# A change to a kernel

A Trainium2 kernel in raw Bass. Each change is traced through the code before it is run; then its result is given, and at the end why.

## The inputs

From the reference program:

~~~python
D_MODEL = 2048
BATCH = 1
SEQ = 256
DEPTH = 1
DEC_BATCH = 8
DEC_SEQ = 4
PAST_LEN = 2048
PAGE_SIZE = 128
A_HEADS = 8
A_DK = 128
A_DV = 128
A_KEY_WIDTH = A_HEADS * A_DK
A_WIDTH = A_HEADS * A_DV
HGRN_CHUNK = 64
B_HEADS = 16
B_KV_HEADS = 4
B_GROUP = B_HEADS // B_KV_HEADS
B_HD = 64
B_WIDTH = B_HEADS * B_HD
B_KV_WIDTH = B_KV_HEADS * B_HD
WINDOW = 128
ATTN_SCALE = 1.0 / math.sqrt(B_HD)
NEG_LOGIT = -1e30
LB_FLOOR = 1e-20
N_BUCKETS = 32
MAX_DISTANCE = 128
MIX_WIDTH = A_WIDTH + B_WIDTH
SPLIT_POINTS = (A_KEY_WIDTH,
                2 * A_KEY_WIDTH,
                2 * A_KEY_WIDTH + A_WIDTH,
                2 * A_KEY_WIDTH + 2 * A_WIDTH,
                2 * A_KEY_WIDTH + 2 * A_WIDTH + B_WIDTH,
                2 * A_KEY_WIDTH + 2 * A_WIDTH + B_WIDTH + B_KV_WIDTH)
IN_WIDTH = 2 * A_KEY_WIDTH + 2 * A_WIDTH + B_WIDTH + 2 * B_KV_WIDTH
D_FF = ((8 * D_MODEL // 3 + 255) // 256) * 256
RMS_EPS = 1e-6
_drawn_inputs = setup_inputs
def setup_inputs(seed: int = 0) -> dict:
    key = jax.random.key(seed)
    ks = jax.random.split(key, 20)
    w = min(WINDOW, PAST_LEN)
    def nrm(k, shape, scale):
        return scale * jax.random.normal(k, shape, jnp.float32)
    return {
        'x_prompt': nrm(ks[0], (BATCH, SEQ, D_MODEL), 1.0),
        'x_sample': nrm(ks[1], (DEC_BATCH, DEC_SEQ, D_MODEL), 1.0),
        'cache_k': nrm(ks[2], (DEPTH, DEC_BATCH, w, B_KV_HEADS, B_HD), 1.0),
        'cache_v': nrm(ks[3], (DEPTH, DEC_BATCH, w, B_KV_HEADS, B_HD), 1.0),
        'state_hgrn': nrm(ks[4], (DEPTH, DEC_BATCH, A_HEADS, A_DK, A_DV), 0.5),
        'norm_mix': 1.0 + nrm(ks[5], (DEPTH, D_MODEL), 0.02),
        'w_in': nrm(ks[6], (DEPTH, D_MODEL, IN_WIDTH), D_MODEL ** -0.5),
        'lower_bounds': 1.0 + nrm(ks[7], (DEPTH, A_KEY_WIDTH), 0.1),
        'hgrn_norm': 1.0 + nrm(ks[8], (DEPTH, A_DV), 0.02),
        'q_norm': 1.0 + nrm(ks[9], (DEPTH, B_HD), 0.02),
        'k_norm': 1.0 + nrm(ks[10], (DEPTH, B_HD), 0.02),
        'attn_sinks': nrm(ks[11], (DEPTH, B_HEADS), 0.5),
        'rel_bias_table': nrm(ks[12], (N_BUCKETS, B_HEADS), 0.5),
        'w_out': nrm(ks[13], (DEPTH, MIX_WIDTH, D_MODEL), MIX_WIDTH ** -0.5),
        'norm_ffn': 1.0 + nrm(ks[14], (DEPTH, D_MODEL), 0.02),
        'w_gate': nrm(ks[15], (DEPTH, D_MODEL, D_FF), D_MODEL ** -0.5),
        'w_up': nrm(ks[16], (DEPTH, D_MODEL, D_FF), D_MODEL ** -0.5),
        'w_down': nrm(ks[17], (DEPTH, D_FF, D_MODEL), D_FF ** -0.5),
    }
def setup_inputs(seed=0):
    import zlib
    import numpy as np
    out = dict(_drawn_inputs(seed))
    spreads = {}
    factors = {'hgrn_norm': 6.212, 'q_norm': 26.227, 'attn_sinks': 82.73, 'norm_ffn': 4.018}
    for name, (base, spread) in spreads.items():
        noise = np.random.default_rng([zlib.crc32(name.encode()), seed]).standard_normal(out[name].shape)
        drawn = base * np.exp(spread * noise) if base else spread * noise
        out[name] = __import__('jax').numpy.asarray(drawn.astype(out[name].dtype))
    for name, factor in factors.items():
        out[name] = (out[name] * factor).astype(out[name].dtype)
    return out
~~~

## The kernel

This version passes the check below. Parts that the changes do not touch are left out, as marked.

~~~python
import math
from contextlib import ExitStack
import numpy as np
import concourse.bass as bass
from concourse import mybir
F32 = mybir.dt.float32
F32R = mybir.dt.float32r
U8 = mybir.dt.uint8
ALU = mybir.AluOpType
ACT = mybir.ActivationFunctionType
AX = mybir.AxisListType
P = 128
D = 2048
KD = D // P
TP = 256
NB, LB = 8, 4
TS = NB * LB
T = TP + TS
NTT = 3
AH = 8
BH, KVH, G, HD = 16, 4, 4, 64
# ... lines 22 to 61 left out
def constants():
    ident = np.eye(P, dtype=np.float32)
# ... lines 64 to 68 left out
    own[np.arange(TS), np.arange(TS) // LB] = 1
    small = np.concatenate([ident, pair_win, whole_win, own], axis=1)
# ... lines 71 to 86 left out
def layer_kernel(nc, x_prompt, x_sample, cache_k, cache_v, state_hgrn, norm_mix, w_in, lower_bounds, hgrn_norm,
# ... lines 88 to 95 left out
    x_spill = nc.dram_tensor("x_spill", (P, KD * T), F32).ap()
    bias_rows = nc.dram_tensor("bias_rows", (BH, P, 384), F32).ap()
    with ExitStack() as ctx:
        def sb(name, shape, dt=F32):
            return ctx.enter_context(nc.sbuf_tensor(name, shape, dt))
        def sem(name):
            return ctx.enter_context(nc.semaphore(name))
# ... lines 103 to 105 left out
        act_h = sb("act_h", [P, KD, T], F32R)
        act_l = sb("act_l", [P, KD, T], F32R)
        mix_h = sb("mix_h", [P, 8, T], F32R)
        mix_l = sb("mix_l", [P, 8, T], F32R)
        reg_x = sb("reg_x", [P, KD * T])
        reg_qkf = sb("reg_qkf", [P, 3 * 8 * T])
        reg_g = sb("reg_g", [P, 8, T])
        reg_v = sb("reg_v", [P, 3072])
        reg_a = sb("reg_a", [P, 3072])
        reg_t = sb("reg_t", [P, 2016])
        small = sb("small", [P, 264])
        masks = sb("masks", [P, len(LEVELS) * P], U8)
        gains = sb("gains", [P, 2, KD])
# ... lines 119 to 122 left out
        ones = sb("ones", [P, P])
        ident = small[:, 0:128]
        pair_win = small[:, 128:192]
        whole_win = small[:, 192:256]
        own = small[0:TS, 256:264]
        xT = reg_x[:, :].rearrange("p (k t) -> p k t", k=KD)
        xtok = reg_qkf[:, 0:NTT * D].rearrange("p (j d) -> p j d", j=NTT)
        q_a = reg_qkf[:, 0:8 * T].rearrange("p (h t) -> p h t", h=AH)
# ... lines 131 to 136 stand in the diff
        scores = reg_a[:, 0:2048].rearrange("p (n h s) -> p n h s", n=2, h=G)
        bias_buf = [reg_a[:, 2048:3072].rearrange("p (h s) -> p h s", h=G),
                    reg_x[:, 0:1024].rearrange("p (h s) -> p h s", h=G)]
        probs_t = reg_x[:, 1024:2048].rearrange("p (b h t) -> p b h t", b=2, h=G)
        v_cache = reg_x[:, 2048:4096].rearrange("p (b c) -> p b c", b=NB)
        k_tok = reg_x[:, 4096:4608].rearrange("p (j c) -> p j c", j=2)
        NK = WIN + TS
        s_scores = reg_a[:, 0:NB * NK].rearrange("p (b s) -> p b s", b=NB)
        s_bias_new = reg_a[:, 1280:1536].rearrange("p (b s) -> p b s", b=NB)
        k_cache = [reg_a[:, 1536:2048].rearrange("p (n c) -> p n c", n=2),
                   reg_t[:, 576:1088].rearrange("p (n c) -> p n c", n=2)]
# ... lines 148 to 150 left out
        s_new_t = reg_t[0:TS, 576:1600].rearrange("p (b m) -> p b m", b=NB)
        s_out = reg_x[:, 640:896].rearrange("p (m t) -> p m t", m=8)
        s_bias = reg_t[:, 1600:1732]
        s_st = reg_t[:, 1732:1772].rearrange("p (n b) -> p n b", n=5)
        norm_rows = reg_t[0:32, 1152:1440]
# ... lines 156 to 160 left out
        masks_f = reg_v[:, 0:len(LEVELS) * P]
        v_a = reg_v[:, :].rearrange("p (j c) -> p j c", j=NTT)
        a_own = reg_a[:, 0:2048].rearrange("p (h j t) -> p h j t", h=AH, j=2)
        a_cross = reg_a[:, 2048:3072].rearrange("p (h t) -> p h t", h=AH)
        a_s = reg_t[0:TS, 1152:1408].rearrange("p (h t) -> p h t", h=AH)
        iT = tmp[:, 2:4, :]
        sig = tmp[:, 0:2, :]
        s0 = reg_x[:, 0:2048].rearrange("p (n b v) -> p n b v", n=2, b=NB)
        v_own = reg_x[0:TS, 2048:4096].rearrange("p (n b v) -> p n b v", n=2, b=NB)
        kt_s = reg_x[0:TS, 4096:4352].rearrange("p (n k) -> p n k", n=2)
        kt_p = reg_t[:, 1408:1920].rearrange("p (n j k) -> p n j k", n=2, j=2)
        st_p = reg_t[:, 576:832].rearrange("p (n v) -> p n v", n=2)
        h_rows = reg_t[0:32, 1408:1696]
# ... lines 174 to 180 stand in the diff
        raw_in = [sem(f"raw_in{i}") for i in range(RAW)]
        high_done = sem("high_done")
        low_done = sem("low_done")
        unit_done = sem("unit_done")
        ones_set = sem("ones_set")
        dve_seq = sem("dve_seq")
# ... lines 187 to 194 stand in the diff
        acth_done = sem("acth_done")
        actl_done = sem("actl_done")
        spilled = sem("spilled")
        reloaded = sem("reloaded")
        qkv_done = sem("qkv_done")
# ... lines 200 to 316 left out
        def ffn_walk(eng, gate_up, down):
# ... lines 318 to 321 left out
                gate_up(2 * j + 2, 2)
                down(2 * j + 1, 1)
                gate_up(2 * j + 3, 3)
                down(2 * j + 2, 2)
            gate_up(NCH - 1, NCH - 1)
            down(NCH - 2, NCH - 2)
# ... lines 328 to 336 stand in the diff
                sp.dma_start(raw[:, slot % RAW, :].rearrange("p (k c) -> p k c", k=k), src)\
                    .then_inc(raw_in[slot % RAW], 16)
            for s in range(S_O):
                load(s, s, win_v[:, :, IN_COLS[s]:IN_COLS[s] + P], KD)
            for s in range(S_O, S_FFN):
                half, m = divmod(s - S_O, 8)
                rows = slice(8, 16) if half == 0 else slice(0, 8)
                load(s, s, wout_v[:, rows, 2 * P * m:2 * P * (m + 1)], 8)
            def gate_up(c, cs):
                for i in range(GU):
                    src = (wg_v if i % 2 == 0 else wu_v)[:, :, bass.ds(c * (FC * P) + P * (i // 2), P)]
                    load(gu_slab(c) + i, gu_slab(cs) + i, src, KD)
# ... lines 349 to 353 left out
            ffn_walk(sp, gate_up, down)
            for q in range(4):
                cols = slice(512 * q, 512 * q + 512)
                sp.wait_ge(yt_copied_a, 2 * q + 2)
                sp.wait_ge(yt_copied_v, q + 1)
                for j in range(2):
                    sp.dma_start(y_prompt[0, P * j:P * j + P, cols], xtok[:, j, cols]).then_inc(y_out, 16)
                sp.dma_start(y_sample.rearrange("b l d -> (b l) d")[:, cols], xtok[0:TS, 2, cols]).then_inc(y_out, 16)
            sp.wait_ge(y_out, 16 * 12)
        @block.gpsimd
        def _(pool):
            nc.gpsimd.memset(ones[:], 1.0).then_inc(ones_set, 1)
            pool.dma_start(masks_f, c_masks).then_inc(early_in, 16)
            with nc.allow_non_contiguous_dma(reason="gains, a few KB"):
                pool.dma_start(gains[:, 0, :], norm_mix.rearrange("o (k p) -> p (o k)", p=P)).then_inc(consts_in, 16)
                pool.dma_start(gains[:, 1, :], norm_ffn.rearrange("o (k p) -> p (o k)", p=P)).then_inc(consts_in, 16)
                for half in range(2):
                    rows = slice(HD * half, HD * half + HD)
                    pool.dma_start(head_g[rows, 0:1], q_norm.rearrange("o d -> d o")).then_inc(consts_in, 16)
                    pool.dma_start(head_g[rows, 1:2], k_norm.rearrange("o d -> d o")).then_inc(consts_in, 16)
# ... lines 374 to 376 left out
                pool.dma_start(early, c_early).then_inc(early_in, 16)
                pool.dma_start(table[0:N_BUCKETS, :], rel_bias_table).then_inc(early_in, 16)
                pool.dma_start(sink_col, attn_sinks.rearrange("o h -> h o")).then_inc(early_in, 16)
# ... lines 380 to 382 left out
            pool.wait_ge(xt_copied, KD)
            pool.dma_start(x_spill, reg_x[:, :]).then_inc(spilled, 16)
            pool.wait_ge(small_in, 16)
            nc.gpsimd.tensor_copy(head_rows.rearrange("p (c d) -> p c d", d=HD),
                                  ident[0:32, 0:20].unsqueeze(2).broadcast_to([32, 20, HD])).then_inc(rows_spread, 1)
# ... lines 388 to 406 left out
            for n in range(2 * KVH):
# ... lines 408 to 413 left out
                nc.gpsimd.tensor_tensor(sc, sc, st[:, n % 2, 4, :].unsqueeze(2).broadcast_to([P, G, width]),
                                        ALU.mult).then_inc(sc_probs, 1)
# ... lines 416 to 420 left out
                rows = slice(LB * n, LB * n + LB)
# ... lines 422 to 446 left out
            for h in range(AH):
# ... lines 448 to 450 left out
                nc.gpsimd.tensor_tensor(
                    v_own[:, h % 2], v_a[0:TS, 2, P * h:P * h + P].unsqueeze(1).broadcast_to([TS, NB, P]),
                    own.unsqueeze(2).broadcast_to([TS, NB, P]), ALU.mult).then_inc(v_owned, 1)
# ... lines 454 to 472 left out
            for m in range(KD):
# ... lines 474 to 476 left out
                nc.gpsimd.tensor_tensor(tmp[:, 1 if m else 0, :], xT[:, m, :], xT[:, m, :], ALU.mult)\
                    .then_inc(sq2_done, 1)
                if m:
                    pool.wait_ge(sq2_done, 2 * m)
                    nc.gpsimd.tensor_tensor(tmp[:, 0, :], tmp[:, 0, :], tmp[:, 1, :], ALU.add).then_inc(sq2_done, 1)
            pool.wait_ge(outs, 16 * n_outs[0])
        @block.scalar
        def _(act):
            seq = [0]
            def link(ins):
                seq[0] += 1
                ins.then_inc(act_seq, 1)
                act.wait_ge(act_seq, seq[0])
            def high(s, slot, units):
                act.wait_ge(raw_in[slot % RAW], 16 * ((s - slot % RAW) // RAW + 1) if isinstance(s, int) else
                            raw_count(s, slot))
# ... lines 493 to 512 stand in the diff
            def evacuate(s):
                act.wait_ge(unit_done, s + 1)
                ps = acc[s % 4][:, 0:T]
                if s < S_F:
                    if s < 8:
                        dst = reg_g[:, s, :]
# ... lines 519 to 521 left out
                    if s < 10:
                        if s >= 2:
                            act.wait_ge(qk_ssq, s - 1)
                        nc.scalar.activation(tmp[:, s % 2, :], ps, ACT.Square).then_inc(qk_sq, 1)
                    nc.scalar.activation(dst, ps, ACT.Copy).then_inc(qkv_done, 1)
# ... lines 527 to 535 left out
                elif s < S_G:
# ... lines 537 to 541 left out
                    nc.scalar.activation(iT[:, h % 2, :], ps, ACT.Copy).then_inc(i_copied, 1)
# ... lines 543 to 547 left out
            def k_halves():
                act.wait_ge(qk_normed, 2)
                for k in range(KVH):
                    src = kvT[HD * (k % 2):HD * (k % 2) + HD, k // 2, :]
                    for half in range(2):
                        nc.scalar.activation(k_both[HD * half:HD * half + HD, k, :], src, ACT.Copy)\
                            .then_inc(k_copied, 1)
            def token_major():
                act.wait_ge(vk_t, 1)
                nc.scalar.activation(v_tok[:, 0:2, :], mx[:, 0, :].rearrange("p (j c) -> p j c", j=2), ACT.Copy)\
# ... lines 558 to 560 left out
                nc.scalar.activation(k_tok[:, 0, :], mx[:, 2, 0:256], ACT.Copy)
                nc.scalar.activation(v_tok[0:TS, 2, :], mx[0:TS, 1, 0:256], ACT.Copy).then_inc(vk_tok, 1)
                nc.scalar.activation(k_tok[0:TS, 1, :], mx[0:TS, 1, 256:512], ACT.Copy).then_inc(vk_tok, 1)
            def exps(n):
# ... lines 565 to 568 left out
                for h in range(G):
                    sc = scores[:, n % 2, h, cols]
                    ins = nc.scalar.activation(sc, sc, ACT.Exp, bias=st[:, n % 2, 1, h:h + 1],
                                               accum_out=st[:, n % 2, 3, h:h + 1])
# ... lines 573 to 582 left out
            def out_high(n):
                k, j = divmod(n, 2)
                act.wait_ge(pv_done, n + 1)
                nc.scalar.activation(mix_h[:, 2 * k:2 * k + 2, P * j:P * j + P],
                                     mx[:, 2, 0:256].rearrange("p (m t) -> p m t", m=2), ACT.Copy).then_inc(mixh_done, 1)
            def q_to_rows():
# ... lines 589 to 596 left out
                for n in range(2):
                    nc.scalar.activation(kT_cache[:, n, :, WIN:NK], kvT[:, 0:2, TP:T], ACT.Copy).then_inc(kn_copied, 1)
            def s_exps():
                act.wait_ge(ss_max, 1)
                nc.scalar.activation(s_st[:, 2, :], s_st[:, 2, :], ACT.Exp)
                for b in range(NB):
                    ins = nc.scalar.activation(s_scores[:, b, :], s_scores[:, b, :], ACT.Exp,
                                               bias=s_st[:, 1, b:b + 1], accum_out=s_st[:, 3, b:b + 1])
                ins.then_inc(ss_exp, 1)
            def s_probs_copy(n):
                act.wait_ge(sp_t, n + 1)
                nc.scalar.activation(s_probs_t[:, 4 * n:4 * n + 4, :],
                                     mx[:, 2 * n, :].rearrange("p (b m) -> p b m", b=4), ACT.Copy)
                nc.scalar.activation(s_new_t[:, 4 * n:4 * n + 4, :],
                                     mx[0:TS, 2 * n + 1, :].rearrange("p (b m) -> p b m", b=4), ACT.Copy)\
                    .then_inc(sp_copied, 1)
            def s_out_copy():
# ... lines 614 to 616 left out
                for g in range(G):
                    ins = nc.scalar.activation(dst[HD * (g % 2):HD * (g % 2) + HD, :, g // 2],
                                               src[:, :, :, LB * g:LB * g + LB], ACT.Copy)
                ins.then_inc(so_copied, 1)
                act.wait_ge(so_copied, 1)
                nc.scalar.activation(mix_h[:, :, TP:T], s_out, ACT.Copy).then_inc(so_copied, 1)
            def v_copy(h):
# ... lines 624 to 626 left out
                nc.scalar.activation(v_a[:, 0:2, P * h:P * h + P],
                                     mx[:, 0, 0:256].rearrange("p (j c) -> p j c", j=2), ACT.Copy)
                nc.scalar.activation(v_a[0:TS, 2, P * h:P * h + P], mx[0:TS, 0, 256:384], ACT.Copy)\
                    .then_inc(v_tokd, 1)
            def sampled_copies(h):
# ... lines 632 to 634 left out
                nc.scalar.activation(kt_s[:, h % 2, :], mx[0:TS, 1, 128:256], ACT.Copy).then_inc(kt_copied, 1)
                nc.scalar.activation(q_a[:, h, TP:T], mx[:, 1, 0:TS], ACT.Copy).then_inc(sm_oc, 1)
            def prompt_out_copy(h):
                act.wait_ge(po_done, h + 1)
                nc.scalar.activation(q_a[:, h, 0:TP], mx[:, h % 2, 0:TP], ACT.Copy).then_inc(po_copied, 1)
            def prompt_state_copies(i):
                act.wait_ge(ktp_done, i + 1)
                nc.scalar.activation(kt_p, mx[:, 2, :].rearrange("p (n j k) -> p n j k", n=2, j=2), ACT.Copy)\
# ... lines 643 to 646 left out
                nc.scalar.activation(st_p, mx[:, 3, 0:256].rearrange("p (n v) -> p n v", n=2), ACT.Copy)\
                    .then_inc(ps_copied, 1)
            def h_squares(heads):
# ... lines 650 to 652 left out
                for h in heads:
                    if h >= 2:
                        act.wait_ge(h_ssq, h - 1)
                    nc.scalar.activation(sig[:, h % 2, :], q_a[:, h, :], ACT.Square).then_inc(h_sq, 1)
            def h_high(heads):
                for h in heads:
                    act.wait_ge(h_gated, h + 1)
                    nc.scalar.activation(act_h[:, h, :], q_a[:, h, :], ACT.Copy).then_inc(hh_done, 1)
            def x2_high(m):
                act.wait_ge(x_added, 17 + m)
                if m == 8:
                    act.wait_ge(unit_done, U_FFN)
                nc.scalar.activation(act_h[:, x2_place(m), :], xT[:, m, :], ACT.Copy, scale=gains[:, 1, m:m + 1])\
                    .then_inc(xgh_done, 1)
# ... lines 667 to 676 stand in the diff
            for s in range(S_FFN):
                if 0 <= s - S_AT < 8:
                    high(s - 1 + WH, s - 1 + WH, units_through(s - 1))
                if 0 <= s - S_AT - 2 < 8:
                    out_high(s - S_AT - 2)
# ... lines 682 to 686 left out
                if s == S_QKN - 1:
                    root(2, norm_rows)
# ... lines 689 to 712 left out
                if s == S_HN + 1:
                    h_squares(range(6, 8))
                    root(3, h_rows)
# ... lines 716 to 728 left out
            for m in range(8, KD):
                x2_high(m)
            high(S_FFN - 1 + WH, S_FFN - 1 + WH, U_FFN)
            root(4, rstd2)
            def gate_up(c, cs):
                for i in range(GU):
                    t, up = divmod(i, 2)
                    n = c * FC + t
                    if not up:
                        act.wait_ge(gate_scaled, n + 1)
                        nc.scalar.activation(tmp[:, 2 + t % 2, :], tmp[:, t % 2, :], ACT.Silu).then_inc(gate_silu, 1)
                    else:
                        act.wait_ge(inner_done, n + 1)
                        nc.scalar.activation(mix_h[:, FC * (cs % 2) + t, :], tmp[:, 4 + t % 2, :], ACT.Copy)\
# ... lines 743 to 751 left out
            def y_copies(q):
                act.wait_ge(yt_done, q + 1)
                for j in (0, 2):
                    rows = P if j < 2 else TS
                    nc.scalar.activation(xtok[0:rows, j, 512 * q:512 * q + 512], mx[0:rows, j, :], ACT.Copy)\
# ... lines 757 to 761 left out
        def _(dve):
            seq = [0]
            def link(ins):
                seq[0] += 1
                ins.then_inc(dve_seq, 1)
                dve.wait_ge(dve_seq, seq[0])
            def low(s, slot, units):
                dve.wait_ge(high_done, s + 1)
                if units is not None:
                    dve.wait_ge(unit_done, units)
                nc.vector.tensor_tensor(wl[:, slot % WL, :], raw[:, slot % RAW, :], wh[:, slot % WH, :].bitcast(F32),
                                        ALU.subtract).then_inc(low_done, 1)
            def mean_square(rows, ps, width, n):
# ... lines 775 to 800 stand in the diff
                nc.vector.tensor_tensor(d, x, r, ALU.subtract).then_inc(lb_sub, 1)
                dve.wait_ge(lb_exp, 1)
                link(nc.vector.reciprocal(r, e))
                link(nc.vector.tensor_tensor(e, e, r, ALU.mult))
                link(nc.vector.tensor_tensor(e, e, e, ALU.subtract))
                link(nc.vector.tensor_scalar(x, e, LB_FLOOR, None, ALU.max))
                link(nc.vector.tensor_scalar(d, e, -1.0, 1.0, ALU.mult, ALU.add))
# ... lines 808 to 810 left out
            def bias_of_rows():
# ... lines 812 to 814 left out
                link(nc.vector.tensor_scalar(head_g[:, 0:1], head_g[:, 0:1], SCALE, None, ALU.mult))
                nc.vector.tensor_copy(masks[:, :], masks_f).then_inc(masks_done, 1)
            def evacuate(s):
                ps = acc[s % 4][:, 0:T]
                if S_F <= s < S_Q:
                    h = s - S_F
                    dve.wait_ge(f_sig, h + 1)
                    nc.vector.tensor_scalar(f_a[:, h, :], f_a[:, h, :], lbs[:, 1, h:h + 1], lbs[:, 0, h:h + 1],
                                            ALU.mult, ALU.add)
                    nc.vector.tensor_scalar(k_a[:, h, :], k_a[:, h, :], lbs[:, 1, h:h + 1], None, ALU.mult)\
                        .then_inc(k_made, 1)
                elif S_Q <= s < S_I:
                    h = s - S_Q
                    dve.wait_ge(q_sig, h + 1)
                    nc.vector.tensor_tensor(q_a[:, h, :], ps, sig[:, h % 2, :], ALU.mult).then_inc(q_made, 1)
                elif S_G <= s < S_O:
                    h = s - S_G
                    dve.wait_ge(g_sig, h + 1)
                    nc.vector.tensor_tensor(reg_g[:, h, :], ps, sig[:, h % 2, :], ALU.mult).then_inc(g_made, 1)
            def qk_rows():
                dve.wait_ge(qk_ssq, 10)
                mean_square(norm_rows, mx[0:32, 0, 0:T], HD, 2)
                nc.vector.reciprocal(norm_rows, norm_rows).then_inc(rows_done, 1)
            def qk_norm():
                for n in range(10):
                    i = KEYS_FIRST[n]
                    dst = reg_g[:, i, :] if i < 8 else kvT[:, i - 8, :]
                    g = head_g[:, 0:1] if i < 8 else head_g[:, 1:2]
                    dve.wait_ge(qk_bc, n + 1)
                    nc.vector.scalar_tensor_tensor(out=dst, in0=dst, scalar=g, in1=mx[:, 1 + n % 3, 0:T],
                                                   op0=ALU.mult, op1=ALU.mult).then_inc(qk_normed, 1)
            def softmax_front(n):
# ... lines 847 to 858 left out
                link(nc.vector.tensor_reduce(st[:, n % 2, 0, :], sc, AX.X, ALU.max))
                sk = sinks[:, G * k:G * k + G].rearrange("p (gg par) -> p par gg", par=2)
                mx4 = st[:, n % 2, 0, :].rearrange("p (par gg) -> p par gg", par=2)
                link(nc.vector.tensor_tensor(mx4, mx4, sk, ALU.max))
                nc.vector.tensor_tensor(es.rearrange("p (par gg) -> p par gg", par=2), sk, mx4, ALU.subtract)
                nc.vector.tensor_scalar(mneg, st[:, n % 2, 0, :], -1.0, None, ALU.mult).then_inc(sc_max, 1)
            def softmax_back(n):
                dve.wait_ge(sc_exp, n + 1)
                link(nc.vector.tensor_tensor(st[:, n % 2, 3, :], st[:, n % 2, 3, :], st[:, n % 2, 2, :], ALU.add))
                nc.vector.reciprocal(st[:, n % 2, 4, :], st[:, n % 2, 3, :]).then_inc(sc_inv, 1)
            def out_low(n):
                k, j = divmod(n, 2)
                dve.wait_ge(mixh_done, n + 1)
                nc.vector.tensor_tensor(mix_l[:, 2 * k:2 * k + 2, P * j:P * j + P],
                                        mx[:, 2, 0:256].rearrange("p (m t) -> p m t", m=2),
                                        mix_h[:, 2 * k:2 * k + 2, P * j:P * j + P].bitcast(F32),
                                        ALU.subtract).then_inc(mixl_done, 1)
# ... lines 876 to 906 left out
            def s_softmax_back():
# ... lines 908 to 910 left out
                nc.vector.tensor_tensor(s_scores, s_scores, s_st[:, 4, :].unsqueeze(2).broadcast_to([P, NB, NK]),
                                        ALU.mult).then_inc(ss_probs, 1)
# ... lines 913 to 947 left out
            def level_up(lv):
                n = LEVELS[lv]
                if lv == 0:
                    nc.vector.tensor_tensor(reg_qkf[:, 0:8 * T], reg_qkf[:, 0:8 * T], reg_qkf[:, 16 * T:24 * T],
                                            ALU.mult).then_inc(lv_next, 1)
# ... lines 953 to 965 left out
                nc.vector.tensor_tensor(fl, fl, fr, ALU.mult).then_inc(lv_next, 1)
# ... lines 967 to 971 left out
            def cross_copy():
# ... lines 973 to 977 left out
                nc.vector.tensor_tensor(k_a[:, :, 0:P], k_a[:, :, 0:P], f_a[:, :, P:P + 1].broadcast_to([P, AH, P]),
                                        ALU.mult).then_inc(lv_next, 1)
            def new_states(h):
                dve.wait_ge(s0_in[h % 2], 16 * (h // 2 + 1))
                for half in range(2):
                    dve.wait_ge(sm_st, 2 * h + half + 1)
                    for b in range(4 * half, 4 * half + 4):
                        s = s0[:, h % 2, b, :]
                        ins = nc.vector.scalar_tensor_tensor(
# ... lines 987 to 989 left out
            def h_norm_rows():
# ... lines 991 to 993 left out
                nc.vector.reciprocal(h_rows, h_rows).then_inc(h_rowsd, 1)
            def h_out(heads):
                def gate(h):
                    dve.wait_ge(h_normed, h + 1)
                    nc.vector.tensor_tensor(q_a[:, h, :], q_a[:, h, :], reg_g[:, h, :], ALU.mult).then_inc(h_gated, 1)
                def lows(h):
                    dve.wait_ge(hh_done, h + 1)
                    nc.vector.tensor_tensor(act_l[:, h, :], q_a[:, h, :], act_h[:, h, :].bitcast(F32),
                                            ALU.subtract).then_inc(hl_done, 1)
# ... lines 1003 to 1019 left out
            def x2_low(m):
                dve.wait_ge(xgh_done, m + 1)
                nc.vector.scalar_tensor_tensor(out=act_l[:, x2_place(m), :], in0=xT[:, m, :],
                                               scalar=gains[:, 1, m:m + 1],
                                               in1=act_h[:, x2_place(m), :].bitcast(F32),
                                               op0=ALU.mult, op1=ALU.subtract).then_inc(xgl_done, 1)
# ... lines 1026 to 1028 left out
            for s in range(S_FFN):
# ... lines 1030 to 1081 left out
                if not (S_SM <= s < S_SM + AH or s == S_FFN - 1):
                    low(s + WL, s + WL, units_through(s))
            for m in range(8, KD):
                x2_low(m)
            low(S_FFN - 1 + WL, S_FFN - 1 + WL, U_FFN)
            dve.wait_ge(ssq2_done, 1)
            mean_square(rstd2, mx[:, 0, 0:T], D, 4)
            nc.vector.reciprocal(rstd2, rstd2).then_inc(rstd2_done, 1)
            dve.wait_ge(rstd2_done, 1)
            def gate_up(c, cs):
                for i in range(GU):
                    t, up = divmod(i, 2)
                    n = c * FC + t
                    ps = acc[bank_gu(cs, i)][:, 0:T]
                    dve.wait_ge(unit_done, units_ffn(c, i, False))
                    if not up:
                        if not (isinstance(c, int) and c == 0 and t < 2):
                            dve.wait_ge(gate_silu, n - 1)
                        nc.vector.tensor_tensor(tmp[:, t % 2, :], ps, rstd2, ALU.mult).then_inc(gate_scaled, 1)
                        dve.wait_ge(gate_silu, n + 1)
                        nc.vector.tensor_tensor(tmp[:, 2 + t % 2, :], tmp[:, 2 + t % 2, :], rstd2, ALU.mult)\
                            .then_inc(gate_ready, 1)
                    else:
# ... lines 1105 to 1107 left out
                        nc.vector.tensor_tensor(tmp[:, 4 + t % 2, :], ps, tmp[:, 2 + t % 2, :], ALU.mult)\
# ... lines 1109 to 1111 left out
                        nc.vector.tensor_tensor(mix_l[:, slot, :], tmp[:, 4 + t % 2, :],
                                                mix_h[:, slot, :].bitcast(F32), ALU.subtract)\
                            .then_inc(innerl_done, 1)
                    ahead(gu_slab(c) + i, gu_slab(cs) + i, units_ffn(c, i, False))
            def ahead(s, slot, units):
                if isinstance(s, int) and s + WL >= N_SLABS:
                    return
                low(s + WL, slot + WL, units)
            def y_copy(q):
                dve.wait_ge(yt_done, q + 1)
                nc.vector.tensor_copy(xtok[:, 1, 512 * q:512 * q + 512], mx[:, 1, :]).then_inc(yt_copied_v, 1)
            def down(c, cs):
                for i in range(DN):
                    if i and isinstance(c, int) and c == NCH - 1:
                        y_copy(i - 1)
                    for n in range(4):
# ... lines 1128 to 1131 left out
                        nc.vector.tensor_tensor(xT[:, m, :], acc[n][:, 0:T], xT[:, m, :], ALU.add)\
                            .then_inc(down_added, 1)
                    ahead(dn_slab(c) + i, dn_slab(cs) + i, units_ffn(c, i, True))
            ffn_walk(dve, gate_up, down)
            y_copy(3)
        @block.tensor
        def _(pe):
# ... lines 1139 to 1162 stand in the diff
                mm(mx[0:BH, 3, 0:384], table[:, :], early[0:33, 0:384], start=True, stop=True).then_inc(lut_done, 1)
            def bias_of_rows():
                pe.wait_ge(lut_copied, 1)
                for l in range(LB):
                    mm(mx[:, 2, 0:132], early[0:BH, 384 + P * l:384 + P * l + P], by_dist[:, 127 - l:127 - l + 132],
                       start=(l == 0), stop=(l == LB - 1))
                for l in range(LB):
                    ins = mm(mx[:, 2, 132:133], early[0:BH, 384 + P * l:384 + P * l + P], sink_col,
                             start=(l == 0), stop=(l == LB - 1))
                ins.then_inc(lut_done, 1)
            def passes(bank, slot, k, cols, a_hi, a_lo, between, place=lambda i: i):
                w_h = wh[:, slot % WH, :].rearrange("p (k c) -> p k c", k=k)
                w_l = wl[:, slot % WL, :].rearrange("p (k c) -> p k c", k=k)
                out = acc[bank][:, 0:T]
                for i in range(k):
                    mm(out, w_h[:, i, cols], a_hi[:, place(i), :], start=(i == 0), stop=False)
                    mm(out, w_h[:, i, cols], a_lo[:, place(i), :], start=False, stop=False)
                between()
                for i in range(k):
                    ins = mm(out, w_l[:, i, cols], a_hi[:, place(i), :], start=False, stop=(i == k - 1))
                ins.then_inc(unit_done, 1)
            def passes_as_they_come(bank, slot, high_sem, low_sem, between, place=lambda i: i):
                w_h = wh[:, slot % WH, :].rearrange("p (k c) -> p k c", k=KD)
                w_l = wl[:, slot % WL, :].rearrange("p (k c) -> p k c", k=KD)
                out = acc[bank][:, 0:T]
                for i in range(KD):
                    pe.wait_ge(high_sem, i + 1)
                    mm(out, w_h[:, i, :], act_h[:, place(i), :], start=(i == 0), stop=False)
                between()
                for i in range(KD):
                    mm(out, w_l[:, i, :], act_h[:, place(i), :], start=False, stop=False)
                for i in range(KD):
                    pe.wait_ge(low_sem, i + 1)
                    ins = mm(out, w_h[:, i, :], act_l[:, place(i), :], start=False, stop=(i == KD - 1))
                ins.then_inc(unit_done, 1)
            def qk_squares(i):
                pe.wait_ge(qk_sq, i + 1)
                mm(mx[0:32, 0, 0:T], pair_win[:, 32 - 2 * i:64 - 2 * i], tmp[:, i % 2, :],
                   start=(i == 0), stop=(i == 9)).then_inc(qk_ssq, 1)
            def qk_broadcast():
                pe.wait_ge(rows_done, 1)
                pe.wait_ge(rows_spread, 1)
                for n in range(10):
# ... lines 1206 to 1208 left out
                    mm(mx[:, 1 + n % 3, 0:T], head_rows[:, P * i:P * i + P], norm_rows, start=True, stop=True)\
                        .then_inc(qk_bc, 1)
            def token_major():
                pe.wait_ge(qkv_done, 12)
                for c in range(2):
                    for j in range(2):
                        ins = nc.tensor.transpose(mx[:, 0, 256 * j + P * c:256 * j + P * c + P],
                                                  kvT[:, 2 + c, P * j:P * j + P], ident)
                ins.then_inc(vk_t, 1)
                pe.wait_ge(qk_normed, 10)
                for c in range(2):
                    nc.tensor.transpose(mx[0:TS, 1, P * c:P * c + P], kvT[:, 2 + c, TP:T], ident)
                    nc.tensor.transpose(mx[0:TS, 1, 256 + P * c:256 + P * c + P], kvT[:, c, TP:T], ident)
                    ins = nc.tensor.transpose(mx[:, 2, P * c:P * c + P], kvT[:, c, P:TP], ident)
# ... lines 1223 to 1356 left out
            def v_transpose(h):
                levels_kept(S_VT + h, 0)
                pe.wait_ge(i_copied, h + 1)
                for j in range(NTT):
                    rows = P if j < 2 else TS
# ... lines 1362 to 1421 left out
            def h_broadcast(heads):
                pe.wait_ge(h_rowsd, 1)
                pe.wait_ge(ps_copied, AH // 2)
                for h in heads:
                    if h >= 3:
                        pe.wait_ge(h_normed, h - 2)
                    mm(mx[:, 1 + h % 3, 0:T], ident[0:32, 2 * h:2 * h + 1].broadcast_to([32, P]), h_rows, start=True, stop=True).then_inc(h_bc, 1)
            def x2_ssq():
                pe.wait_ge(sq2_done, 2 * KD - 1)
                mm(mx[:, 0, 0:T], ones[:, :], tmp[:, 0, :], start=True, stop=True).then_inc(ssq2_done, 1)
# ... lines 1432 to 1477 left out
                    prompt_states(s - S_PS)
                if s in (S_HN, S_HN + 1):
                    h_squares(range(4 * (s - S_HN) + 2, 4 * (s - S_HN) + 4))
                if s in (S_HN + 2, S_HN + 3):
                    h_broadcast(range(4 * (s - S_HN - 2) + 2, 4 * (s - S_HN - 2) + 4))
# ... lines 1483 to 1489 stand in the diff
                    pe.wait_ge(f_sig, p - S_F + 1)
                elif p < S_I:
                    pe.wait_ge(q_made, p - S_Q + 1)
                elif p < S_G:
                    pe.wait_ge(i_copied, p - S_I + 1)
# ... lines 1495 to 1498 left out
            for s in range(S_FFN):
# ... lines 1500 to 1504 left out
                if s < S_O:
# ... lines 1506 to 1509 left out
                    if s == 0:
                        passes_as_they_come(0, 0, acth_done, actl_done, between)
                    else:
                        passes(s % 4, s, KD, slice(0, P), act_h, act_l, between)
                else:
# ... lines 1515 to 1519 left out
                    for n in range(2):
                        u = U_O + 2 * (s - S_O) + n
                        unit_free(u)
                        a_hi, a_lo = (act_h, act_l) if hgrn else (mix_h, mix_l)
# ... lines 1524 to 1527 left out
            def gate_up(c, cs):
                for i in range(GU):
# ... lines 1530 to 1549 left out
                    else:
                        passes(bank, gu_slab(cs) + i, KD, slice(0, P), act_h, act_l, between, x2_place)
            def y_group(q):
# ... lines 1553 to 1556 left out
                for j in range(NTT):
                    rows = P if j < 2 else TS
# ... lines 1559 to 1618 left out
~~~

## The check

Each version is built for the chip and then run in the instruction-level simulator with its race detector on. The run must end, and the outputs must be finite and agree with the reference within bounds. A version can fail by a data race, a semaphore race, a deadlock, NaN or inf, wrong values, a read of memory that it has not written, or a refusal by the build. The simulator fills memory that was never written with NaN and refuses most reads of bytes that still belong to an earlier tile. The race detector takes semaphore waits and drains, with what follows from them, as order. Queue order serves between TensorE's matmuls and transposes, except in the row-tile case below; on another engine it does not order a compute instruction's write after an earlier compute instruction's read, whatever the distance. It also counts as data races, when nothing orders them, two engines on one PSUM bank and 32-partition quadrant, reads included; two matmuls from different row tiles of one tiling mode into one bank and quadrant; and two Pool instructions in which different Q7 cores both read or both write the same 16 partitions, the cores being counted from each operand's start partition. A wait on an engine's compute instruction covers its earlier compute instructions. Most reads of SBUF or PSUM bytes last written under another tensor's name are refused, padding included.

## Change 1, to the kernel above

~~~diff
--- before.py
+++ after.py
@@ -131,6 +131,14 @@
         k_a = reg_qkf[:, 8 * T:16 * T].rearrange("p (h t) -> p h t", h=AH)
         f_a = reg_qkf[:, 16 * T:24 * T].rearrange("p (h t) -> p h t", h=AH)
         tmp = reg_t[:, :].rearrange("p (n t) -> p n t", t=T)
+        x_ssq = reg_t[:, 1728 - 288:1728 - 288 + NTT]
+        rms_diag = reg_t[:, 0:NTT * P].rearrange("p (j t) -> p j t", j=NTT)
+        def xn(k):
+            if k < 8:
+                return reg_g[:, k, :]
+            if k < 15:
+                return reg_v[:, 1024 + T * (k - 8):1024 + T * (k - 7)]
+            return tmp[:, 2, :]
         kvT = reg_v[:, 0:1152].rearrange("p (c t) -> p c t", c=4)
         k_both = reg_v[:, 1152:2304].rearrange("p (k t) -> p k t", k=KVH)
         v_tok = reg_v[:, 2304:3072].rearrange("p (j c) -> p j c", j=NTT)
@@ -174,7 +182,7 @@
         rstd2 = tmp[:, 6, :]
         acc = [ctx.enter_context(nc.psum_tensor(f"acc{i}", [P, 512], F32)) for i in range(4)]
         mx = ctx.enter_context(nc.psum_tensor("mx", [P, 4, 512], F32))
-        x_in = sem("x_in")
+        x_in = [sem(f"x_in{j}") for j in range(NTT)]
         consts_in = sem("consts_in")
         small_in = sem("small_in")
         early_in = sem("early_in")
@@ -187,8 +195,11 @@
         act_seq = sem("act_seq")
         xt_done = sem("xt_done")
         xt_copied = sem("xt_copied")
-        sq_done = sem("sq_done")
+        ssq_zero = sem("ssq_zero")
         ssq_done = sem("ssq_done")
+        diag_made = sem("diag_made")
+        rms_spread = sem("rms_spread")
+        rms_copied = sem("rms_copied")
         ms_done = sem("ms_done")
         rt_done = sem("rt_done")
         xn_done = sem("xn_done")
@@ -328,9 +339,9 @@
             down(NCH - 1, NCH - 1)
         @block.sync
         def _(sp):
+            sp.dma_start(xtok[0:TS, 2, :], x_sample.rearrange("b l d -> (b l) d")).then_inc(x_in[2], 16)
             for j in range(2):
-                sp.dma_start(xtok[:, j, :], x_prompt[0, P * j:P * j + P, :]).then_inc(x_in, 16)
-            sp.dma_start(xtok[0:TS, 2, :], x_sample.rearrange("b l d -> (b l) d")).then_inc(x_in, 16)
+                sp.dma_start(xtok[:, j, :], x_prompt[0, P * j:P * j + P, :]).then_inc(x_in[j], 16)
             def load(s, slot, src, k):
                 if not (isinstance(s, int) and s < RAW):
                     sp.wait_ge(low_done, s - RAW + 1)
@@ -493,20 +504,24 @@
                 if units is not None:
                     act.wait_ge(unit_done, units)
                 nc.scalar.activation(wh[:, slot % WH, :], raw[:, slot % RAW, :], ACT.Copy).then_inc(high_done, 1)
-            def x_tiles():
-                for k in range(KD):
-                    act.wait_ge(xt_done, k + 1)
-                    nc.scalar.activation(xT[:, k, :], mx[:, k % 4, 0:T], ACT.Copy).then_inc(xt_copied, 1)
-                    if k >= 2:
-                        act.wait_ge(ssq_done, k - 1)
-                    nc.scalar.activation(tmp[:, k % 2, :], mx[:, k % 4, 0:T], ACT.Square).then_inc(sq_done, 1)
+            def x_squares():
+                act.wait_ge(ssq_zero, 1)
+                for n, j in enumerate((2, 0, 1)):
+                    rows = P if j < 2 else TS
+                    if n:
+                        act.wait_ge(ssq_done, n)
+                    act.wait_ge(x_in[j], 16)
+                    nc.scalar.activation(reg_g[0:rows, :, :].rearrange("p h t -> p (h t)")[:, 0:D], xtok[0:rows, j, :],
+                                         ACT.Square, accum_out=x_ssq[0:rows, j:j + 1]).then_inc(ssq_done, 1)
+            def x_tile(k):
+                act.wait_ge(xt_done, k + 1)
+                nc.scalar.activation(xT[:, k, :], mx[:, k % 4, 0:T], ACT.Copy).then_inc(xt_copied, 1)
             def root(n, rows):
                 act.wait_ge(ms_done, n)
                 nc.scalar.activation(rows, rows, ACT.Sqrt).then_inc(rt_done, 1)
-            def x_high():
-                for k in range(KD):
-                    act.wait_ge(xn_done, k + 1)
-                    nc.scalar.activation(act_h[:, k, :], tmp[:, 2 + k % 4, :], ACT.Copy).then_inc(acth_done, 1)
+            def x_high(k):
+                act.wait_ge(xn_done, k + 1)
+                nc.scalar.activation(act_h[:, k, :], xn(k), ACT.Copy).then_inc(acth_done, 1)
             def lower_bound():
                 act.wait_ge(lb_sub, 1)
                 nc.scalar.activation(lbs[:, 2, :], lbs[:, 1, :], ACT.Exp).then_inc(lb_exp, 1)
@@ -667,10 +682,17 @@
             def raw_count(s, slot):
                 return (s - slot % RAW) * 16 // RAW + 16
             act.dma_start(small[:, :], c_small).then_inc(small_in, 16)
-            x_tiles()
-            root(1, tmp[:, 6, :])
+            x_squares()
+            for k in range(4):
+                x_tile(k)
+            root(1, x_ssq)
+            for k in range(4, 8):
+                x_tile(k)
             high(0, 0, None)
-            x_high()
+            for k in range(KD):
+                if k < KD - 8:
+                    x_tile(k + 8)
+                x_high(k)
             lower_bound()
             high(1, 1, None)
             high(2, 2, None)
@@ -775,26 +797,28 @@
                 nc.vector.tensor_scalar(rows, ps, 1.0 / width, EPS, ALU.mult, ALU.add).then_inc(ms_done, 1)
                 dve.wait_ge(rt_done, n)
             def norm1():
-                dve.wait_ge(ssq_done, KD)
-                mean_square(tmp[:, 6, :], acc[0][:, 0:T], D, 1)
-                link(nc.vector.reciprocal(tmp[:, 6, :], tmp[:, 6, :]))
+                nc.vector.memset(x_ssq, 0.0).then_inc(ssq_zero, 1)
+                dve.wait_ge(ssq_done, NTT)
+                mean_square(x_ssq, x_ssq, D, 1)
+                link(nc.vector.reciprocal(x_ssq, x_ssq))
+                dve.wait_ge(small_in, 16)
+                for j in range(NTT):
+                    nc.vector.tensor_scalar(rms_diag[:, j, :], ident, x_ssq[:, j:j + 1], None, ALU.mult)\
+                        .then_inc(diag_made, 1)
+                dve.wait_ge(rms_spread, 1)
+                nc.vector.tensor_copy(tmp[:, 6, :], acc[0][:, 0:T]).then_inc(rms_copied, 1)
+                dve.wait_ge(rms_copied, 1)
                 dve.wait_ge(consts_in, 16 * 9)
-                def xn_low(k):
+                dve.wait_ge(early_in, 64)
+                for k in range(KD):
+                    dve.wait_ge(xt_copied, k + 1)
+                    nc.vector.scalar_tensor_tensor(out=xn(k), in0=xT[:, k, :], scalar=gains[:, 0, k:k + 1],
+                                                   in1=tmp[:, 6, :], op0=ALU.mult, op1=ALU.mult).then_inc(xn_done, 1)
+                low(0, 0, None)
+                for k in range(KD):
                     dve.wait_ge(acth_done, k + 1)
-                    nc.vector.tensor_tensor(act_l[:, k, :], tmp[:, 2 + k % 4, :], act_h[:, k, :].bitcast(F32),
-                                            ALU.subtract).then_inc(actl_done, 1)
-                for k in range(KD):
-                    if k >= 4:
-                        dve.wait_ge(actl_done, k - 3)
-                    nc.vector.scalar_tensor_tensor(out=tmp[:, 2 + k % 4, :], in0=xT[:, k, :],
-                                                   scalar=gains[:, 0, k:k + 1], in1=tmp[:, 6, :],
-                                                   op0=ALU.mult, op1=ALU.mult).then_inc(xn_done, 1)
-                    if k >= 2:
-                        xn_low(k - 2)
-                    if k == 5:
-                        low(0, 0, None)
-                xn_low(KD - 2)
-                xn_low(KD - 1)
+                    nc.vector.tensor_tensor(act_l[:, k, :], xn(k), act_h[:, k, :].bitcast(F32), ALU.subtract)\
+                        .then_inc(actl_done, 1)
             def lower_bound():
                 x, d, e, r = (lbs[:, n, :] for n in range(4))
                 link(nc.vector.tensor_copy(r, x))
@@ -1139,24 +1163,26 @@
             mm = nc.tensor.matmul
             def x_transpose(k):
                 if k >= 4:
-                    pe.wait_ge(sq_done, k - 3)
+                    pe.wait_ge(xt_copied, k - 3)
                 for j in range(NTT):
                     rows = P if j < 2 else TS
                     ins = nc.tensor.transpose(mx[:, k % 4, P * j:P * j + rows], xtok[0:rows, j, P * k:P * k + P],
                                               ident[0:rows, 0:rows])
                 ins.then_inc(xt_done, 1)
-            def x_ssq(k):
-                pe.wait_ge(sq_done, k + 1)
-                mm(acc[0][:, 0:T], ones[:, :], tmp[:, k % 2, :], start=(k == 0), stop=(k == KD - 1))\
-                    .then_inc(ssq_done, 1)
-            pe.wait_ge(x_in, 48)
+            def spread_rms():
+                for j in range(NTT):
+                    rows = P if j < 2 else TS
+                    pe.wait_ge(diag_made, j + 1)
+                    ins = mm(acc[0][:, P * j:P * j + rows], ones[:, :], rms_diag[:, j, 0:rows], start=True, stop=True)
+                ins.then_inc(rms_spread, 1)
+            for j in range(NTT):
+                pe.wait_ge(x_in[j], 16)
             pe.wait_ge(small_in, 16)
             pe.wait_ge(ones_set, 1)
-            for k in range(KD + 2):
-                if k < KD:
-                    x_transpose(k)
-                if k >= 2:
-                    x_ssq(k - 2)
+            for k in range(KD):
+                x_transpose(k)
+                if k == 7:
+                    spread_rms()
             def bias_by_distance():
                 pe.wait_ge(early_in, 64)
                 pe.wait_ge(at_zero, 1)
@@ -1483,7 +1509,7 @@
             def unit_free(u):
                 p = u - 4
                 if p < 0:
-                    pe.wait_ge(ms_done, 1) if u == 0 else None
+                    pe.wait_ge(rms_copied, 1) if u == 0 else None
                 elif p < S_F:
                     pe.wait_ge(qkv_done, p + 1)
                 elif p < S_Q:
~~~

### Trace

**Step 1. The hunks.**
- Views: `x_ssq` is reg_t columns 1440 to 1442. `rms_diag` is reg_t 0 to 383. `xn(k)` is reg_g for k<8, reg_v 1024 to 3039 for k 8 to 14, and tmp 2 (reg_t 576 to 863) for k=15.
- Semaphores: `x_in` becomes three; `ssq_zero`, `diag_made`, `rms_spread` and `rms_copied` are new; `sq_done` goes.
- sync: the sample load goes first, one semaphore per token tile.
- ACT functions: `x_squares` with `accum_out`; `x_tile` and `x_high` become per k.
- ACT order: squares, tiles 0 to 3, root, tiles 4 to 7, `high(0)`, then x_tile(k+8) with x_high(k).
- DVE `norm1`: memset, root handshake, three diagonals, copy of acc[0], all xn, `low(0)`, all lows.
- PE: transposes wait on `xt_copied`; `spread_rms` follows k=7.
- `unit_free(0)` waits on `rms_copied`.

**Step 2. Extents.** T is 288, so reg_t's 2016 columns are seven tiles. `x_ssq` lies in tmp 5 (1440 to 1727), clear of rms_diag, tmp 2 and tmp 6 (1728 to 2015). xn(8) starts at 1024 and xn(14) ends at 1024 + 7·288 = 3040, below 3072. The flattened reg_g has 2304 columns and the squares use 2048. No SBUF tensor is added.

**Step 3. Sum of squares.** Can partitions 32 to 127 of column 2 be unwritten? `nc.vector.memset(x_ssq, 0.0).then_inc(ssq_zero, 1)` covers all 128, and ACT waits for `ssq_zero` first. The trips are j=2 (32 rows), 0 and 1. Each waits its own x_in at 16, and the second and third wait ssq_done 1 and 2, which orders the overlapping writes of reg_g. Each accumulator goes to its own zeroed column, so adding and overwriting agree. DVE waits `ssq_done` 3, scales in place and raises ms_done; ACT takes Sqrt at ms_done 1; DVE resumes at rt_done 1 and the reciprocal is linked. Unused rows hold about 1000, finite.

**Step 4. Spreading.** DVE waits small_in before reading `ident`. rms_diag[p,j,t] = ident[p,t]·r[p,j]. The product with `ones` gives r[t,j] on every partition, in columns 0 to 127, 128 to 255 and 256 to 287 of acc[0]. In tile 2 columns below 32 meet only zeros from partitions 32 up. Does the second `start=True` damage the first result? The Trainium skill's PSUM page says that the flag clears bits over the bank, not data, and nothing accumulates here afterwards. PE waits diag_made 1, 2 and 3 and has waited ones_set. Output is fp32, past no bank edge: 1152 bytes of 2048.

**Step 5. acc[0] bank.** DVE's copy waits `rms_spread`, raised by the last of three PE matmuls, which complete in order. The next PE write to acc[0] is unit 0, behind `pe.wait_ge(rms_copied, 1) if u == 0`. No conflict. DVE then waits on rms_copied itself before reading tmp 6.

**Step 6. Deadlock walk.** PE transposes 0 to 3 freely, and 4 to 7 at xt_copied 1 to 4. ACT supplies those copies before root(1), so nothing loops. Root depends only on the squares and DVE. At k=7 PE stops for diag_made 3, reached after rt_done 1, which ACT gives after x_tile(3). PE then does 8 at xt_copied 5, which ACT's x_tile(4) gives. ACT's trip k=0: x_tile(8) needs xt_done 9, given; x_high(0) needs xn_done 1, which needs xt_copied 1 and the DMA counts. Middle trip k=7: x_tile(15) needs xt_done 16, whose transpose needs xt_copied 12, done at trip 3. xn(15) needs xt_copied 16, done at trip 7; x_high(15) is last. DVE's `low(0)` needs high_done 1, issued before ACT's loop. The DMA counts: two gains and four head loads give 96 of 144, and the other three are in lines left out. `early_in` has four printed loads, 64, issued before pool's wait on xt_copied. No cycle.

**Step 7. mx bank reuse.** The removed `x_ssq(15)` made PE wait sq_done 16, and so for ACT's last reads of mx. Now PE's last wait there is xt_copied 12. Could `bias_by_distance` write mx bank 3 while ACT copies tile 15 out of bank 3? Its own waits are early_in and at_zero, neither of which covers that. Its call site is left out. If it is inside `between` of unit 0, the printed loop `pe.wait_ge(high_sem, i + 1)` has already reached acth_done 16, and ACT gave that after x_tile(15), so it is ordered. A call before unit 0 would collide. The printed lines show `between` as the slot for side work but not this call; nothing printed shows the collision.

**Step 8. xn storage.** The reg_g writes follow ssq_done 3, so the square scratch is finished. x_high(k) reads after xn_done k+1; the low of k waits acth_done k+1, which also orders DVE's own earlier write. Later ACT `evacuate(0)` overwrites reg_g[:,0]: it waits unit_done 1, and PE raised that after actl_done 16, so all DVE reads are done. The reg_v and tmp users come later still, behind the same semaphore. rms_diag's overwriters in tmp 0 and 1 also wait unit_done, behind the PE reads. x_ssq's region is next touched after that too.

**Step 9. Data already in reg_v.** masks_f is reg_v from 0, and DVE copies it out in `bias_of_rows`, after norm1. Does xn from 1024 hit it? LEVELS is left out; up to eight levels fit below 1024. The views of `early`, `table` and `sink_col` are left out as well. The new `dve.wait_ge(early_in, 64)` orders those loads before xn writes but would not save data that xn overwrote and PE needs later. Whether any overlap exists cannot be read from the printed lines. reg_g too is written by ACT without a wait on early_in, and its printed users come later.

**Step 10. Remaining spots.** xtok's ACT reads are closed through ssq_done, DVE and PE before any evacuation writes reg_qkf. xT reads by DVE precede actl_done, and the spill still waits xt_copied 16. Five semaphores are added net; the total is not printed. Operands start at partition 0, and the VectorE product has both tensors in SBUF.

**Step 11. Weighing.** All printed orders close and the arithmetic matches the old norm. The riskiest new access is xn over reg_g and reg_v; its scratch hazard is closed by `dve.wait_ge(ssq_done, NTT)` and its reuse by the actl_done waits before unit_done. Residual doubt sits in the placement of early data (wrong values) and in the bank 3 call site (a race). A pass is the forecast.

Verdict before the run: it passes the check (chance of passing: 73 in 100).

### Result

The version passed the check.

## Why change 1 passed

A near version failed with a data race:

~~~text
RaceCondition: Single-core race (core 0)
WRITE(reg_g) without proper synchronization with prior op WRITE(reg_g) which is Activation instruction #2, but this WRITE is only synchronized with Activation instructions through #0.
Prior Instruction I-732 : ACT Activation wait:S[x_in2]>=16 out=[dt.float32@reg_g_set:[[2304, 32], [1, 2048]], dt.float32@reg_t_set+1442:[[2016, 32], [1, 1]]] in=[dt.float32@reg_qkf_set+4096:[[6912, 32], [1, 2048]], 0, 1, 0] func=ActivationFunctionType.Square  update:S[ssq_done]++1
[cut]
~~~

From that version to this one:

~~~diff
--- before.py
+++ after.py
@@ -507,6 +507,8 @@
             def x_squares():
                 act.wait_ge(ssq_zero, 1)
-                for j in (2, 0, 1):
+                for n, j in enumerate((2, 0, 1)):
                     rows = P if j < 2 else TS
+                    if n:
+                        act.wait_ge(ssq_done, n)
                     act.wait_ge(x_in[j], 16)
                     nc.scalar.activation(reg_g[0:rows, :, :].rearrange("p h t -> p (h t)")[:, 0:D], xtok[0:rows, j, :],
~~~

The easiest place to break is the scratch in `x_squares`. All three Square activations write their full output to columns 0 to 2047 of `reg_g`, the sample tile on partitions 0 to 31 and the other two on all 128, so the writes overlap; each has its own `accum_out` column. The scratch is never wanted, yet each write is still a write.

The line that keeps it right is `act.wait_ge(ssq_done, n)` under `if n:`. With order 2, 0, 1, the second Square waits for count 1 and the third for count 2, so each starts after the earlier write has completed.

The near version has no such wait. Its message names a prior Square with `wait:S[x_in2]>=16`, output `reg_g` with 32 partitions by 2048 columns, and accumulator at `reg_t` 1442: the sample tile, j=2. The later write is "only synchronized with Activation instructions through #0", while the prior one is #2. The message cuts off the later instruction; it is likely the j=0 Square, next on the queue. The deciding rule follows from the message and the repair: ACT issue order did not order the overlapping writes, and the added waits did. Whether a chip would go wrong without the wait is not run.

DVE's later `xn` writes into `reg_g` are closed by `dve.wait_ge(ssq_done, NTT)`, and the accumulator columns by `ssq_zero`.

The trace in hindsight. The forecast was right. Step 3 decided it: it ran the trips 2, 0, 1 and closed the `reg_g` overlap with waits for `ssq_done` 1 and 2, exactly the lines that the near version lacks.



Steps 7 and 9 rested on left-out lines: the call site of the early bias work on `mx` bank 3, and the places of `early`, `table` and `sink_col`. Step 6 took three of the nine `consts_in` loads from left-out lines. The pass settles these for the simulator: no race was reported there, the run ended, and the values agreed.

To carry over. When several ScalarE instructions with `accum_out` share one throwaway output, check that a wait or an explicit drain orders each after the previous one, because the checker does not take ScalarE queue order as order between overlapping writes, even unused ones.
